# A change to a kernel

A Trainium2 kernel in Tile. Each change is traced through the code before it is run; then its result is given, and at the end why.

## The inputs

From the reference program:

~~~python
D_MODEL = 1024
BATCH = 1
SEQ = 1024
DEPTH = 1
HEAD_DIM = 64
N_HEADS = 4
BRANCH_W = N_HEADS * HEAD_DIM
N_BRANCH = 4
Q_BLOCK = 128
CMP_BLOCK = 32
SEL_BLOCK = 64
SEL_TOPK = 16
NSA_WINDOW = 512
SWA_WINDOW = 128
SWA_KV_HEADS = 2
RET_CHUNK = 128
RMS_EPS = 1e-6
LN_EPS = 1e-5
NEG_INF = -1e30
TINY = 1e-30
FORCED_SCORE = 1e4
IN_WIDTHS = (
    BRANCH_W, 6 * HEAD_DIM, 3 * N_HEADS, BRANCH_W,
    BRANCH_W, SWA_KV_HEADS * HEAD_DIM, SWA_KV_HEADS * HEAD_DIM, BRANCH_W,
    BRANCH_W, BRANCH_W, BRANCH_W, BRANCH_W,
    BRANCH_W, BRANCH_W, BRANCH_W, BRANCH_W,
)
IN_W = sum(IN_WIDTHS)
IN_OFFSETS = tuple(int(v) for v in np.cumsum(IN_WIDTHS)[:-1])
D_MIX = D_MODEL
D_CONF = D_MIX // 4
D_ATT = D_MIX // 4
D_SC = D_MIX // 4
D_POOL = D_MIX - D_CONF - D_ATT - D_SC
N_ATT_HEADS = D_ATT // HEAD_DIM
CONF_KERNEL = 31
SC_KERNEL = 3
POOL_WINDOWS = (2, 4, 8, 16)
N_POOL_GROUPS = len(POOL_WINDOWS)
POOL_GROUP_DIM = D_POOL // N_POOL_GROUPS
D_FF = 4 * D_MODEL
def setup_inputs(seed=0):
    out = dict(first_inputs(seed))
    for name, value in second_inputs(seed + 1).items():
        if name != "x":
            out[name + "_2"] = value
    return out
def setup_inputs(seed=0):
    import zlib
    import numpy as np
    out = dict(_drawn_inputs(seed))
    spreads = {}
    factors = {'b_ada': 3.53,
     'norm_g': 3.641,
     'cmp_pos': 8.0,
     'sink': 200.0,
     'b_forget_2': 8.0,
     'conf_ln_g_2': 3.643,
     'conf_ln_b_2': 21.35,
     'pool_scale_2': 2.775,
     'g_ple_pre_2': 5.764}
    for name, (base, spread) in spreads.items():
        noise = np.random.default_rng([zlib.crc32(name.encode()), seed]).standard_normal(out[name].shape)
        drawn = base * np.exp(spread * noise) if base else spread * noise
        out[name] = jnp.asarray(drawn.astype(out[name].dtype))
    for name, factor in factors.items():
        out[name] = (out[name] * factor).astype(out[name].dtype)
    return out
~~~

## The kernel

This version passes the check below. Parts that the changes do not touch are left out, as marked.

~~~python
from contextlib import ExitStack
import numpy as np
import concourse.bass as bass
import concourse.tile as tile
from concourse import mybir
from concourse._compat import with_exitstack
F32 = mybir.dt.float32
F32R = mybir.dt.float32r
AF = mybir.ActivationFunctionType
ALU = mybir.AluOpType
AX = mybir.AxisListType
PSUM = bass.MemoryType.PSUM
DRAM = bass.MemoryType.DRAM
P = 128
S = 1024
D = 1024
NT = S // P
KC = D // P
NEG = -1e30
# ... lines 20 to 26 stand in the diff
    f = np.float32
    p = np.arange(P)[:, None]
    c = {}
    rel = p + 896 - np.arange(1024)[None, :]
    c["trel"] = np.where(rel >= 0, -rel, NEG)
    rel = p + 512 - np.arange(640)[None, :]
    c["wrel"] = np.where((rel >= 0) & (rel < 512), -rel, NEG)
    rel = p + 128 - np.arange(256)[None, :]
    b = np.where((rel >= 0) & (rel < 128), -rel, NEG)
    c["brel"], c["brel2"] = b[:, :128], b[:, 128:]
    t = (np.arange(NT)[None, :, None] * P + p[:, :, None])
    dist = t - (np.arange(32)[None, None, :] * 32 + 31)
    c["crel"] = np.where(dist >= 0, -dist, NEG).reshape(P, 256)
    lg = np.log(f(1.0) - np.asarray(2.0 ** (-5.0 - np.arange(4)), f)).astype(f)
    i = np.arange(P)
    diff = (i[None, :] - i[:, None]).astype(f)
# ... lines 43 to 46 left out
    c["zeta"] = np.repeat(zeta.T, 64, axis=1)
    c["ident"] = np.eye(P)
# ... lines 49 to 59 left out
    for names in (_C1, _C2):
        a = np.concatenate([np.asarray(c[n], f) for n, _ in names], axis=1)
        assert a.shape == (P, sum(k for _, k in names))
        out.append(np.ascontiguousarray(a, f))
    return out
@with_exitstack
def hybrid_then_mix_kernel(ctx: ExitStack, tc, I, c1, c2, out, dbg=None, upto=99):
    nc = tc.nc
    ve, ac, po, pe, sy = nc.vector, nc.scalar, nc.gpsimd, nc.tensor, nc.sync
    dbg = dbg or {}
    main = ctx.enter_context(tc.tile_pool(name="main", bufs=1))
    ps = ctx.enter_context(tc.tile_pool(name="ps", bufs=1, space=PSUM))
    dram = ctx.enter_context(tc.tile_pool(name="dram", bufs=1, space=DRAM))
    NBLK, NW = _T["NBLK"], _T["NW"]
    uid = [0, 0]
    cur = [main]
    def nm(s):
        uid[0] += 1
        return f"{s}_{uid[0]}"
    def blk(dt=F32, shape=(P, 1024)):
        return main.tile(list(shape), dt, name=nm("blk"), tag="blk", bufs=NBLK)
    def tmp(tag, n, bufs=2, dt=F32):
        return cur[0].tile([P, n], dt, name=nm(tag), tag=tag, bufs=bufs)
    def small(n, tag="sm", bufs=12):
        return main.tile([P, n], F32, name=nm(tag), tag=f"{tag}{n}", bufs=bufs)
    def bank(tag, bufs):
        return ps.tile([P, 512], F32, name=nm(tag), tag=tag, bufs=bufs)
    def mmb():
        return bank("mm", _T["MM"])
    def stb():
        return bank("s", _T["SB"])
    def trb():
        return bank("t", _T["TB"])
    def obk():
        return bank("o", _T["OB"])
    stream_pos = {}
    class stream:
        def __init__(self, name, first):
            self.name = name
            stream_pos.setdefault(name, first)
        def __enter__(self):
            if self.name is None:
# ... lines 102 to 104 left out
        def __exit__(self, *a):
            if self.name is None:
# ... lines 107 to 110 left out
    def pick(key, pattern):
        i = turn.get(key, 0)
        turn[key] = i + 1
        return pattern[i % len(pattern)]
    def copy(dst, src, eng, scale=None):
        if eng == "a":
            return ac.activation(dst, src, AF.Copy, scale=1.0 if scale is None else scale)
        if scale is None:
            return ve.tensor_copy(dst, src)
        return ve.tensor_scalar_mul(dst, src, scale)
    def sub_lo(lo, x, hi, eng="v", scale=1.0):
        if eng == "p":
            po.tensor_tensor(lo, x, hi.bitcast(F32), op=ALU.subtract)
        else:
            ve.scalar_tensor_tensor(out=lo, in0=x, scalar=scale, in1=hi.bitcast(F32), op0=ALU.mult, op1=ALU.subtract)
# ... lines 126 to 136 left out
    def split_w(w, raws, per, n, tag, bufs, hieng, loeng):
        for b, raw in raws:
            hi = main.tile([P, per, n], F32R, name=nm("wh"), tag=tag, bufs=bufs or NW)
            lo = main.tile([P, per, n], F32R, name=nm("wl"), tag=tag, bufs=bufs or NW)
# ... lines 141 to 145 left out
    def load_w(srcs, n, kc=KC, per=None, tag="w", bufs=None, hieng=None, loeng=None, dma=None, order=None):
        per = per or min(kc, 1024 // n)
        w = W()
        w.h, w.l, w.per = {}, {}, per
        raws = []
        order = order or range(kc // per)
        for i, b in enumerate(order):
            raw = main.tile([P, per, n], F32, name=nm("wr"), tag=tag, bufs=bufs or NW)
            for src, c0 in srcs:
                (dma or sy).dma_start(raw[:, :, c0:c0 + src.shape[2]], src[:, b * per:(b + 1) * per, :])
            raws.append((b, raw))
            if len(raws) == _T["SG"] or i == len(order) - 1:
                split_w(w, raws, per, n, tag, bufs, hieng, loeng)
                raws = []
        w.hi = lambda k, c0, c1: w.h[k // per][:, k % per, c0:c1]
        w.lo = lambda k, c0, c1: w.l[k // per][:, k % per, c0:c1]
        return w
    def kview(ap):
        return ap.rearrange("(k p) n -> p k n", p=P)
    class A:
        def __init__(self, nk=KC):
            self.nk = nk
            self.h = [[None] * ((nk + 1) // 2) for _ in range(2)]
            self.l = [[None] * ((nk + 1) // 2) for _ in range(2)]
        def alloc(self, half, kp):
            if self.h[half][kp] is not None:
                return
            self.h[half][kp] = blk(F32R, (P, 2, 512))
            self.l[half][kp] = blk(F32R, (P, 2, 512))
        def hi(self, k, half, c0=0, c1=512):
            return self.h[half][k // 2][:, k % 2, c0:c1]
        def lo(self, k, half, c0=0, c1=512):
            return self.l[half][k // 2][:, k % 2, c0:c1]
    def mm3(dst, items):
        n = len(items)
        for i, (sh, sl, mh, ml) in enumerate(items):
            pe.matmul(dst, sh, mh, start=(i == 0), stop=False)
            pe.matmul(dst, sh, ml, start=False, stop=False)
            last = pe.matmul(dst, sl, mh, start=False, stop=(i == n - 1))
        return last
    pend = []
    def later(n, fn):
        pend.append([n, fn])
    convs = []
    def conv_steps(n):
        for _ in range(n):
# ... lines 192 to 196 left out
    def product_done(last):
        conv_steps(_T["CPP"])
        due = []
        for e in pend:
            e[0] -= 1
            if e[0] <= 0:
                due.append(e)
        for e in due:
            pend.remove(e)
            with tc.issue_after(last.ins):
                e[1]()
    def gemm_T(dst, w, c0, a, half, ks=None):
        return mm3(dst, [(w.hi(k, c0, c0 + P), w.lo(k, c0, c0 + P), a.hi(k, half), a.lo(k, half))
                         for k in (ks or range(a.nk))])
    def gemm_N(dst, a, t, w, c0, c1, ks=None):
        half, o = t // 4, (t % 4) * P
        return mm3(dst, [(a.hi(k, half, o, o + P), a.lo(k, half, o, o + P), w.hi(k, c0, c1), w.lo(k, c0, c1))
                  for k in (ks or range(a.nk))])
    def transpose(dst, src, ident):
        pe.transpose(dst, src, ident)
# ... lines 217 to 220 left out
    ident = C2["ident"]
# ... lines 222 to 227 left out
    for _, ap, o, n in vecs:
# ... lines 229 to 236 left out
    for name, _, _, n in vecs:
        V[name] = cols[:, o:o + n]
        o += n
    def rstd_of(dst, ss, n, eps, m=1):
# ... lines 241 to 243 left out
        ac.activation(scr, src, AF.Square, accum_out=dst)
# ... lines 245 to 249 left out
    cur[0] = start.enter_context(tc.tile_pool(name="st", bufs=1))
# ... lines 251 to 269 left out
    def proj(half, early=False):
        if half not in pin:
# ... lines 272 to 302 left out
    def x_norm(half):
        for t in range(4 * half, 4 * half + 4):
            xt = xin[t]
# ... lines 306 to 311 left out
        for kp in range(4):
# ... lines 313 to 327 left out
        dst = xT[half, kp][:, j, :]
        ac.activation(hT.hi(k, half), src, AF.Identity, scale=a_, bias=s_)
        ve.tensor_scalar(dst, src, a_, s_, op0=ALU.mult, op1=ALU.add)
        sub_lo(hT.lo(k, half), dst, hT.hi(k, half), "vp"[j])
    def x_mod(half, kps):
        for kp in kps:
# ... lines 334 to 336 left out
    def wcols(c0, n=256, **kw):
# ... lines 338 to 342 left out
    ve.scalar_tensor_tensor(out=sc[:], in0=sc[:], scalar=1.0, in1=V["c"], op0=ALU.add, op1=ALU.mult)
# ... lines 344 to 348 left out
    def ada(c0, n, new_u, new_w, dma, side=(), new_t=None):
# ... lines 350 to 370 left out
    def ada_cols(c0):
        us = ada(c0, 256, st_tile("adau", 6, [256]), st_tile("wada", _T["WB"], [4, 256]), load, _T["PEA"], st_tile("adat", 2, [256]))
# ... lines 373 to 390 left out
        elif c in "01" and int(c) < _T["PS"]:
# ... lines 392 to 401 left out
    for kp in range(4):
        if kp in _T["FW"]:
# ... lines 404 to 420 left out
        for q in range(4):
            w, c = first_w[q // 2], q % 2 * P
            for k in (2 * kp, 2 * kp + 1):
                wh, wl, ah, al = w.hi(k, c, c + P), w.lo(k, c, c + P), hT.hi(k, 0), hT.lo(k, 0)
# ... lines 425 to 460 left out
        for half in range(2):
            z_half(a, w, half, evac, ms)
    def z_half(a, w, half, evac, ms=(0, 1)):
        for m in ms:
            b = mmb()
            last = gemm_T(b[:], w, m * P, a, half)
# ... lines 467 to 476 left out
    class Y:
# ... lines 478 to 482 left out
        def hi(self, k, half, c0=0, c1=512):
            return self.h[k][:, half * 512 + c0:half * 512 + c1]
        def lo(self, k, half, c0=0, c1=512):
            return self.l[k][:, half * 512 + c0:half * 512 + c1]
# ... lines 487 to 505 left out
        for _ in range(n):
# ... lines 507 to 509 left out
    def pre(n=1):
        for b_, g in pre_todo[:n]:
            wm = kview(I["w_merge"][0, b_])
            w = load_w([(wm[:, :, g * 256:(g + 1) * 256], 0)], 256)
            for half in range(2):
                for m in range(2):
                    b = mmb()
                    last = gemm_T(b[:], w, m * P, hT, half)
# ... lines 518 to 520 left out
                    d = dram.tile([P, 512], F32, name=nm("pre"), tag=nm("pre"), bufs=1)
# ... lines 522 to 525 left out
    def branch_d():
        qT, kT = [blk(), blk()], [blk(), blk()]
        for half in range(2):
            if half:
# ... lines 530 to 532 left out
                cur[0] = att1.enter_context(tc.tile_pool(name="att1", bufs=1))
# ... lines 534 to 548 left out
        ac.activation(g2, g2, AF.Tanh, scale=0.5)
        ve.tensor_scalar(g2, g2, 0.5, 0.5, op0=ALU.mult, op1=ALU.add)
# ... lines 551 to 578 left out
                    (po if _T["QXP"] else ve).tensor_tensor(qx[:, p * P:(p + 1) * P], qT[p][:, cs], C1["xi"][:, p * P:(p + 1) * P], op=ALU.mult)
# ... lines 580 to 626 left out
    def q_stack(tiles, b, half, scales):
        cs = slice(half * 512, (half + 1) * 512)
        for hh in range(2):
            r, x_ = slice(hh * 64, hh * 64 + 64), slice(64 - hh * 64, 128 - hh * 64)
# ... lines 631 to 637 left out
    def k_stack(kh, kl, b, half):
        cs = slice(half * 512, (half + 1) * 512)
        for hh in range(2):
            r, x_ = slice(hh * 64, hh * 64 + 64), slice(64 - hh * 64, 128 - hh * 64)
# ... lines 642 to 644 left out
    def k_dup(kh, kl, b, half, r):
        cs = slice(half * 512, (half + 1) * 512)
        x_ = slice(64 - r.start, 128 - r.start)
# ... lines 648 to 650 left out
    def scores(qs, kh, kl, i, lo, diag=None):
        n = i - lo + 1
        for c0 in range(0, n, 4):
# ... lines 654 to 658 left out
            last = diag is not None and c0 + w // P == n
# ... lines 660 to 663 left out
    def pv(dst, Pm, n, lo, v, start=True, stop=True):
        for c0 in range(0, n, 4):
# ... lines 666 to 670 left out
            t3 = tp[:, :w * P].rearrange("p (j q) -> p j q", q=P)
# ... lines 672 to 684 left out
    def softmax_pair(i, lo, qs, kh, kl, bias, slopes, heads, sink=None, weight=None, diag=None, new=None, norm=None):
# ... lines 686 to 718 left out
    class Vals:
        def __init__(self, nh, spare=0):
            self.nh = nh
            self.per = 8 // nh
            shape = (P, self.per, nh, 2, 64)
            self.t = [cur[0].tile(list(shape), F32R, name=nm("cst"), tag="cst", bufs=2) if k < spare else blk(F32R, shape)
                      for k in range(NT // self.per)]
        def put(self, t, src, scale):
            d = self.t[t // self.per][:, t % self.per]
            s3 = src.rearrange("p (h c) -> p h c", c=64)
# ... lines 729 to 732 left out
    def to_tokens(vT):
        v = Vals(2)
        for c0 in range(0, NT, 4):
# ... lines 736 to 739 left out
            s3 = tp[:].rearrange("p (h c) -> p h c", c=64)
# ... lines 741 to 746 left out
        for half in range(2):
# ... lines 748 to 764 left out
    def branch_b():
# ... lines 766 to 780 left out
        def tile_of(p, i, qs):
            kh, kl = kd[p]
            o_ = obk()
            lo = max(0, i - 1)
# ... lines 785 to 790 left out
        return attend(y, lambda p: q_pair(908, p), tile_of, _T["FB"])
    def branch_a():
# ... lines 793 to 797 left out
        tp = trb()
# ... lines 799 to 820 left out
        for j, src in enumerate((kc2, vc2)):
# ... lines 822 to 827 left out
        ve.scalar_tensor_tensor(out=h2, in0=t[:64, :64], scalar=1.0, in1=hid[0:64, :64], op0=ALU.add, op1=ALU.mult)
# ... lines 829 to 857 left out
        def tile_of(p, i, qs):
# ... lines 859 to 891 left out
            lo = max(0, i - 4)
# ... lines 893 to 901 left out
        return attend(y, lambda p: q_pair(0, p), tile_of, _T["FA"])
    def branch_c():
# ... lines 904 to 920 left out
        def tile_of(p, i, ops):
# ... lines 922 to 924 left out
            for hh in range(2):
                f = cur[0].tile([P, 1024], F32, name=nm("Pm"), tag="Pm", bufs=_T["PM"])
                be = cur[0].tile([P, 1024], F32, name=nm("Pm"), tag="Pm", bufs=_T["PM"])
                for b, o, wd in scores(qs[hh], kh[hh], kl[hh], i, 0):
                    ac.activation(f[:, o:o + wd], b[:, :wd], AF.Sigmoid, scale=-1.0)
                    ac.activation(be[:, o:o + wd], b[:, :wd], AF.Sigmoid)
                for tl, fv in ((f, 1.0), (be, 0.0)):
                    po.affine_select(out=tl[:, n - P:n], in_=tl[:, n - P:n], pattern=[[-1, P]], compare_op=ALU.is_gt,
                                     fill=fv, base=0, channel_multiplier=1)
                ve.tensor_tensor_scan(out=f[:, n - 1::-1], data0=f[:, n - 1::-1], data1=f[:, n - 1::-1], initial=1.0,
                                      op0=ALU.mult, op1=ALU.min)
                (ve if hh else po).tensor_tensor(be[:, :n - 1], be[:, :n - 1], f[:, 1:n], op=ALU.mult)
                pv(o_[:, hh * 256:(hh + 1) * 256], be, i + 1, 0, v[0].at(2 * p + hh))
            y.put(p, i, o_)
        return attend(y, setup, tile_of, _T["FC"])
    acc_d = [[[dram.tile([P, 512], F32, name=f"acc{b}_{m}_{q}", tag=f"acc{b}_{m}_{q}", bufs=1) for q in range(2)]
              for m in range(KC)] for b in range(3)]
    gT = A()
    def merge(bi, y, step):
        wm = kview(I["w_merge"][0, bi])
        wb = kview(I["w_br"][0, bi])
        wbr = [None]
        def group(g):
            w = None
            if (bi, 2 * g, 0) not in pre_d:
                w = load_w([(wm[:, :, g * 256:(g + 1) * 256], 0)], 256)
            if g % 2 == 0:
                wbr[0] = load_w([(wb[:, :, g * 256:(g + 2) * 256], 0)], 512, kc=2, tag="w")
            for half in range(2):
                for m in range(2):
                    k = 2 * g + m
                    acc = tmp("acc", 512)
                    if step:
                        sy.dma_start(acc[:], acc_d[step - 1][k][half][:])
                    t = tmp("tz", 512)
                    if w is None:
                        sy.dma_start(t[:], pre_d[bi, k, half][:])
                    else:
                        gp = mmb()
                        gemm_T(gp[:], w, m * P, hT, half)
                        with stream(_T["STE"], -10000000):
                            ac.activation(t[:], gp[:], AF.Tanh, scale=0.5)
                    bp = mmb()
                    gemm_T(bp[:], wbr[0], (g % 2) * 256 + m * P, y, half)
                    with stream(_T["STE"], -10000000):
                        if step == 0:
                            ve.scalar_tensor_tensor(out=acc[:], in0=t[:], scalar=1.0, in1=bp[:], op0=ALU.add, op1=ALU.mult)
                        else:
                            ve.scalar_tensor_tensor(out=t[:], in0=t[:], scalar=1.0, in1=bp[:], op0=ALU.add, op1=ALU.mult)
                            po.tensor_tensor(acc[:], t[:], acc[:], op=ALU.add)
                        if step == 3:
                            if m == 0:
                                gT.alloc(half, g)
                            copy(gT.hi(k, half), acc[:], "a", 0.5)
                            sub_lo(gT.lo(k, half), acc[:], gT.hi(k, half), "v", 0.5)
                        else:
                            sy.dma_start(acc_d[step][k][half][:], acc[:])
        for g in range(4):
            fillers.append(lambda g=g: group(g))
    gate = main.tile([P, 8, 12], F32, name="agate", tag="agate", bufs=1)
    yd = branch_d()
    if _T["AG"] == 2:
        ada_gate()
    if "b" not in str(_T["FD"]):
        ada_gate_sum()
    for pq in range(2):
        for hf in range(2):
            dump(f"yd_{pq}_{hf}", yd.hi(pq, hf).bitcast(F32))
# ... lines 993 to 997 left out
    for pq in range(2):
        for hf in range(2):
            dump(f"ya_{pq}_{hf}", ya.hi(pq, hf).bitcast(F32))
    if upto <= 3:
        return
    merge(0, ya, 1)
    yc = branch_c()
    fill(4)
    for pq in range(2):
        for hf in range(2):
            dump(f"yc_{pq}_{hf}", yc.hi(pq, hf).bitcast(F32))
    merge(2, yc, 2)
    yb = branch_b()
    fill(4)
    merge(1, yb, 3)
    fill(4)
    for k in range(8):
        for hf in range(2):
            dump(f"mg_{k}_{hf}", gT.hi(k, hf).bitcast(F32))
# ... lines 1017 to 1022 stand in the diff
        half, o = t // 4, (t % 4) * P
        if t % 4 == 0:
            for kp in range(4):
                dst.alloc(half, kp)
        for g in range(2):
            tp = trb()
            for q in range(4):
                transpose(tp[:, q * P:(q + 1) * P], xn[:, (4 * g + q) * P:(4 * g + q + 1) * P], ident)
            for kp in (2 * g, 2 * g + 1):
                src = tp[:, (kp - 2 * g) * 256:(kp - 2 * g) * 256 + 256].rearrange("p (k t) -> p k t", k=2)
                copy(dst.h[half][kp][:, :, o:o + P], src, "a")
                sub_lo(dst.l[half][kp][:, :, o:o + P], src, dst.h[half][kp][:, :, o:o + P], "v")
    def ot(n=1024, bufs=3, tag="ot"):
        return cur[0].tile([P, n], F32, name=nm(tag), tag=f"{tag}{n}", bufs=bufs)
    def pre_norm(src, gb, scr):
        ss = small(1)
        sumsq(ss[:], src, scr)
        r = small(1)
        rstd_of(r[:], ss[:], D, 1e-6)
        ve.scalar_tensor_tensor(out=scr, in0=src, scalar=r[:, 0:1], in1=gb, op0=ALU.mult, op1=ALU.mult)
        return scr
    def half_w(w_ap, n, in_blk, order=None):
        return load_w([(w_ap[:, :, n * 512:(n + 1) * 512], 0)], 512, order=order, **(dict(tag="blk", bufs=NBLK) if in_blk else {}))
    def out_phase(a, w, evac0, finish, ks=None, early=()):
        for t in range(NT):
            for n in range(t in early, 2):
                m = mmb()
                last = gemm_N(m[:], a, t, w[n], 0, 512, ks)
                evac0(t, n, m)
# ... lines 1052 to 1058 stand in the diff
    row = {}
    def bcast(ap):
        t = ot(1024, 3, "gb")
        ac.dma_start(t[:], ap)
        return t
    gb = bcast(gate_d[:])
    fg = bcast(I["final_g"].rearrange("(o n) -> o n", o=1).to_broadcast([P, 1024]))
    gp = bcast(I["g_mix_pre_2"].to_broadcast([P, 1024]))
    def evac_out1(t, n, m):
        cs = slice(n * 512, (n + 1) * 512)
        if n == 0:
            xt[t] = ot(1024, 2, "xt")
            sy.dma_start(xt[t][:], x[t * P:(t + 1) * P, :])
            row[t] = ot(1024, 2, "row")
        r = row[t][:, cs]
        ve.tensor_mul(r, m[:], gb[:, cs])
        po.tensor_tensor(r, xt[t][:, cs], r, op=ALU.add)
        sumsq(ssq[t][:, n:n + 1], r, xt[t][:, cs])
    def finish_out1(t):
# ... lines 1078 to 1081 left out
        X = row[t]
        ve.scalar_tensor_tensor(out=X[:], in0=X[:], scalar=r[:, 0:1], in1=fg[:], op0=ALU.mult, op1=ALU.mult)
        sy.dma_start(x2_d[t][:], X[:])
        if "x2" in dbg:
            sy.dma_start(dbg["x2"][t * P:(t + 1) * P, :], X[:])
        xn = pre_norm(X[:], gp[:], ot(1024, 2, "xn")[:])
        later(3, lambda: to_T(hT2, t, xn))
    w_o = kview(I["w_out"][0])
    out_phase(gT, [half_w(w_o, 0, False), half_w(w_o, 1, True)], evac_out1, finish_out1)
    w_in2 = kview(I["w_in_2"][0])
    mix = A()
    def wcols2(*c):
        n = 256 // len(c)
        return load_w([(w_in2[:, :, a:a + n], i * n) for i, a in enumerate(c)], 256)
    def conf_group(m):
        u, w = blk(), wcols2(m * P, 256 + m * P)
        def evac(b, j, half):
            cs = slice(half * 512, (half + 1) * 512)
            if j == 0:
                copy(u[:, cs], b[:], "v")
            else:
                t = tmp("tz", 512)
                ac.activation(t[:], b[:], AF.Tanh, scale=0.5)
                ve.scalar_tensor_tensor(out=u[:, cs], in0=t[:], scalar=1.0, in1=u[:, cs], op0=ALU.add, op1=ALU.mult)
# ... lines 1106 to 1116 left out
    ac.dma_start(dw_r[:], I["w_conf_dw_2"][0])
    sc_r = blk(F32, (3, 256))
    ac.dma_start(sc_r[:], I["w_sc_2"][0])
    dwc = main.tile([P, 2, 34], F32, name="dwc", tag="dwc", bufs=1)
    for m in range(2):
        tp = trb()
        transpose(tp[:, :31], dw_r[:, m * P:(m + 1) * P], ident[:31, :31])
        transpose(tp[:, 31:34], sc_r[:, m * P:(m + 1) * P], ident[:3, :3])
        ve.tensor_scalar_mul(dwc[:, m, 0:31], tp[:, 0:31], 0.5)
        ve.tensor_copy(dwc[:, m, 31:34], tp[:, 31:34])
    def tap(acc, u, l, w, first, c0=0, c1=S):
        if first:
            ve.tensor_scalar_mul(acc[:, c0:c1], u[:, c0:c1], w)
        else:
            c = max(c0, l)
            ve.scalar_tensor_tensor(out=acc[:, c:c1], in0=u[:, c - l:c1 - l], scalar=w, in1=acc[:, c:c1], op0=ALU.mult, op1=ALU.add)
    us, accs = [], [blk(), blk()]
    def conv(m, half):
        for l in range(31):
            tap(accs[m], us[m], l, dwc[:, m, 30 - l:31 - l], l == 0, half * 512, half * 512 + 512)
            yield
    first, conf_evac = [], []
    for m in range(2):
        u, w, evac = conf_group(m)
        us.append(u)
        first.append(w)
        conf_evac.append(evac)
        z_half(hT2, w, 0, evac)
        convs.append(conv(m, 0))
# ... lines 1146 to 1150 left out
    ph = ctx.enter_context(ExitStack())
    cur[0] = ph.enter_context(tc.tile_pool(name="att2", bufs=1))
    def xb(dt=F32, shape=(P, 1024)):
        return cur[0].tile(list(shape), dt, name=nm("xb"), tag="xb", bufs=2)
# ... lines 1155 to 1168 left out
    ve.scalar_tensor_tensor(out=fe[:], in0=f2, scalar=-1.0, in1=f2, op0=ALU.mult, op1=ALU.min)
    ac.activation(fe[:], fe[:], AF.Exp)
    ac.activation(fe[:], fe[:], AF.Ln, bias=1.0)
    ve.scalar_tensor_tensor(out=f2, in0=f2, scalar=0.0, in1=fe[:], op0=ALU.min, op1=ALU.subtract)
    cF, lf, on = [cur[0].tile([4, 1024], F32, name=nm("Pm"), tag="Pm", bufs=_T["PM"]) for _ in range(3)]
    po.memset(on[:], 1.0)
    for g in range(2):
        tp = trb()
# ... lines 1177 to 1179 left out
    ve.tensor_tensor_scan(out=cF[:], data0=on[:], data1=lf[:], initial=0.0, op0=ALU.mult, op1=ALU.add)
# ... lines 1181 to 1204 left out
    def conf_rest():
        wp = W()
        raw = main.tile([P, 2, 256], F32, name=nm("wr"), tag="w", bufs=NW)
        hi, lo = [cur[0].tile([P, 2, 256], F32R, name=nm("wp"), tag="wp", bufs=2) for _ in range(2)]
# ... lines 1209 to 1211 left out
        wp.hi = lambda k, c0, c1: hi[:, k, c0:c1]
        wp.lo = lambda k, c0, c1: lo[:, k, c0:c1]
        sa = A(2)
        for half in range(2):
# ... lines 1216 to 1253 left out
        for half in halves:
# ... lines 1255 to 1258 left out
    def short_conv(m):
        if True:
# ... lines 1261 to 1268 left out
            z_group(hT2, load_w([(w_in2[:, :, 1540 + m * P:1540 + (m + 1) * P], 0)], 128),
# ... lines 1270 to 1274 left out
    def pooling():
        bd = cur[0].tile([P, 2, P], F32, name="bd", tag="bd", bufs=1)
        po.memset(bd[:], 0.0)
        for g in range(4):
            r = slice((g % 2) * 64, (g % 2) * 64 + 64)
            ac.dma_start(bd[r, g // 2, r], I["w_pool_2"][0, g])
        gs = [blk(), blk()]
        z_group(hT2, wcols2(2052), lambda b, m, half: copy(gs[m][:, half * 512:(half + 1) * 512], b[:], "a"))
        for m in range(2):
            g = gs[m]
            s0, s1 = g, blk()
            steps = (1, 2) if m == 0 else (1, 2, 4, 8)
            def shift_add(eng, dst, src, l, r=slice(0, P)):
                eng.tensor_tensor(dst[r, l:], src[r, :S - l], src[r, l:], op=ALU.add)
                copy(dst[r, :l], src[r, :l], "v")
            s2 = blk()
            shift_add(po, s1, g, 1)
            if m == 0:
                lo_, hi_ = slice(0, 64), slice(64, 128)
                shift_add(po, s2, s1, 2, hi_)
                ve.tensor_copy(s2[lo_, :], s1[lo_, :])
                fin, fre = s2, s1
            else:
                lo_, hi_ = slice(0, 64), slice(64, 128)
                shift_add(po, s2, s1, 2)
                shift_add(po, s1, s2, 4)
                shift_add(po, s2, s1, 8, hi_)
                ve.tensor_copy(s2[lo_, :], s1[lo_, :])
                fin, fre = s2, s1
            ve.scalar_tensor_tensor(out=fre[:, 16:], in0=fin[:, 16:], scalar=C2["invw"][:, m:m + 1], in1=g[:, 16:],
                                    op0=ALU.mult, op1=ALU.subtract)
            ve.tensor_mul(fre[:, :16], fin[:, :16], C2["icnt"][:, m * 16:(m + 1) * 16])
            ve.tensor_sub(fre[:, :16], fre[:, :16], g[:, :16])
            for half in range(2):
                cs = slice(half * 512, (half + 1) * 512)
                b = mmb()
                pe.matmul(b[:], bd[:, m, :], fre[:, cs], start=True, stop=True)
                ac.activation(fin[:, cs], b[:], AF.Copy, scale=V["pool_scale"][:, m:m + 1])
            y32[6 + m] = fin
    def second_qk():
        qk1, w, evac = qk_group(1)
        z_group(hT2, w, evac)
        qk.append(qk1)
    gains = []
    def load_gains():
        for name in ("g_mix_post_2", "g_mlp_pre_2"):
            gains.append(row_bcast(I[name].to_broadcast([P, 1024]), 1024))
    def out_early():
        for t in range(NT // 2):
            m = mmb()
            gemm_N(m[:], mix, t, w_half[0], 0, 512, ks_o)
# ... lines 1326 to 1329 left out
            ve.tensor_mul(early[t], m[:], gains[0][:, :512])
            yield
    steps = dict(A=attention(0), B=attention(1), c=conf_rest(), e=out_early())
    works = dict(g=load_gains, s0=lambda: short_conv(0), s1=lambda: short_conv(1), t=lambda: conv_steps(140), q=second_qk, p=pooling)
# ... lines 1334 to 1339 left out
    w_o = kview(I["w_out_2"][0])
    w_half, ks_o = [None, None], [2 * b + j for b in _T["KS"] for j in range(2)]
    ssq_all = main.tile([P, 2 * NT], F32, name="ssr", tag="ssr", bufs=1)
    ssq2 = [ssq_all[:, 2 * t:2 * t + 2] for t in range(NT)]
    early = {}
    def out_weights():
        w_half[0] = half_w(w_o, 0, False, _T["KS"])
    works["w"] = out_weights
    for n in _T["WORK"].split():
        for _ in range(int(n[1:]) if n[0] in "ABce" and n[1:] else 1):
            works[n[0] if n[0] in steps else n]()
        conv_steps(_T["CS"] if n[0] in "A" else 0)
    for k in range(8):
        for hf in range(2):
            dump(f"{('conf', 'att', 'sc', 'pool')[k // 2]}_{k % 2}_{hf}", mix.hi(k, hf).bitcast(F32))
    ph.close()
    uid[1] = 0
# ... lines 1357 to 1362 stand in the diff
    gpost, gpre = gains
    def evac_out2(t, n, m):
        cs = slice(n * 512, (n + 1) * 512)
        if n == 0 or t in early:
            row[t] = ot(1024, 2, "row")
            xt[t] = ot(1024, 2, "xt")
            sy.dma_start(xt[t][:], x2_d[t][:])
        scr = ot(512, 2, "scr")
        sumsq(ssq[t][:, n:n + 1], m[:], scr[:])
        ve.tensor_mul(row[t][:, cs], m[:], gpost[:, cs])
    def finish_out2(t):
        s_ = small(1)
        ve.tensor_add(s_[:], ssq[t][:, 0:1], ssq[t][:, 1:2])
        r = small(1)
        rstd_of(r[:], s_[:], D, 1e-6)
        X = xt[t]
        for c0, c1, src in [(0, 512, early[t]), (512, 1024, row[t][:, 512:])] if t in early else [(0, 1024, row[t][:])]:
            ve.scalar_tensor_tensor(out=X[:, c0:c1], in0=src, scalar=r[:, 0:1], in1=X[:, c0:c1], op0=ALU.mult, op1=ALU.add)
        sy.dma_start(h2_d[t][:], X[:])
# ... lines 1382 to 1470 stand in the diff
        if j == 0:
            row[t] = blk()
            xt[t] = blk()
            sy.dma_start(xt[t][:], proj_d[t][:])
        r = row[t][:, cs]
        e = xt[t][:, cs]
        ac.activation(r, m, AF.Tanh, scale=0.5)
        ve.scalar_tensor_tensor(out=r, in0=r, scalar=1.0, in1=e, op0=ALU.add, op1=ALU.mult)
        sumsq(ssq[t][:, j:j + 1], r, e)
        (po if _T["PLP"][j] == "p" else ve).tensor_tensor(r, r, lpost[:, cs], op=ALU.mult)
    def finish_ple(t):
        n = len(pieces(t))
        s_ = small(1)
        ve.tensor_tensor(s_[:], ssq[t][:, 0:1], ssq[t][:, 1:2], op=ALU.add)
        if n == 3:
            ve.tensor_tensor(s_[:], s_[:], ssq[t][:, 2:3], op=ALU.add)
        r = small(1)
        rstd_of(r[:], s_[:], D, 1e-6)
        for c0 in (0, 512):
            cs = slice(c0, c0 + 512)
# ... lines 1491 to 1498 stand in the diff
            evac_ple(t, j, c0, c1, m[:, :c1 - c0])
            product_done(last)
        finish_ple(t)
    ph.close()
_INS = ["x", "c", "w_ada", "b_ada", "norm_g", "w_in", "cmp_pos", "cmp_w1", "cmp_w2", "sink", "w_merge", "w_br", "w_out",
        "final_g", "p_2", "g_mix_pre_2", "w_in_2", "b_forget_2", "w_conf_dw_2", "conf_ln_g_2", "conf_ln_b_2",
        "w_conf_pw_2", "w_sc_2", "w_pool_2", "pool_scale_2", "w_out_2", "g_mix_post_2", "g_mlp_pre_2", "w_up_2",
        "w_down_2", "g_mlp_post_2", "g_ple_pre_2", "w_ple_gate_2", "w_ple_proj_2", "g_ple_post_2"]
def kernel(**inputs):
    import concourse.bacc as _bacc
    from concourse.bass_utils import run_bass_kernel_spmd as _run
    nc = _bacc.Bacc("TRN2", target_bir_lowering=False, num_devices=1)
    arrays, aps = {}, {}
    data = {name: np.ascontiguousarray(inputs[name]) for name in _INS}
    data["const_1"], data["const_2"] = _shape_constants()
    for name, a in data.items():
        arrays[f"in_{name}_dram"] = a
        aps[name] = nc.dram_tensor(f"in_{name}_dram", a.shape, mybir.dt.from_np(a.dtype), kind="ExternalInput").ap()
# ... lines 1517 to 1521 left out
~~~

## The check

Each version is built for the chip and then run in the instruction-level simulator with its race detector on. The run must end, and the outputs must be finite and agree with the reference within bounds. A version can fail by a data race, a semaphore race, a deadlock, NaN or inf, wrong values, a read of memory that it has not written, or a refusal by the build. The simulator fills memory that was never written with NaN and refuses most reads of bytes that still belong to an earlier tile. Tile gives a tile its slot at its first write; tiles of one tag take their slots in the order in which the code first writes them, while other ready work may be reordered; a deadlock over slots is found when the kernel is built.

## Change 1, to the kernel above

~~~diff
--- before.py
+++ after.py
@@ -20,7 +20,7 @@
 LOW = -3e38
 SLOPES = [2.0 ** -2, 2.0 ** -4, 2.0 ** -6, 2.0 ** -8]
 QS = 0.125
-_T = dict(STA='s', XN1=0, PWT=1, PO='0x1', PO2={}, PS=2, PSX=0, PSE='a', PB=99, PEA=(0, 1, 4), WB=8, XL=3, CLO='p', STE=None, STW=None, ST1='b', ST2='b', PLP='pvv', WLO2='p', QXP=1, LW='vp', LM=4, FD={0: 'g', 1: 'b', 6: 'g'}, FW=(0, 2), AG=0, PREO=(0, 2, 1), PMB=0, PWB=1, PM=3, SG=2, FA={(0, 2): 'g', (0, 3): 'mmm', (0, 7): 'qm', (1, 0): 'gg', (1, 6): 'gz'}, FB={(0, 3): 'm', (0, 7): 'qm', (1, 3): 'm', (1, 5): 'z', (1, 7): 'm'}, FC={(0, 3): 'mm', (0, 7): 'q', (1, 3): 'zm', (1, 6): 'm'}, NORM='v', NORM2='v', CS=8, MM=2, SB=2, TB=3, OB=1, WHI='aaav', WLO='pv', PTH='a', NW=9, NBLK=31, PTB=2, XN=1, AS=(2, 4, 6, 7), CPP=2, CALT=1, WORK='s0 A A A A A A A A s1 q t B c B B c c B p w B 5 6b c c c 4 0a 1a g 6a 7 3a 2 e e c c c B e B c B 1b e 0b 3b', KS=(2, 0, 3, 1))
+_T = dict(STA='s', XN1=0, PWT=1, PO='0x1', PO2={}, PS=2, PSX=0, PSE='a', PB=99, PEA=(0, 1, 4), WB=8, XL=3, CLO='p', STE=None, STW=None, ST1='b', ST2='b', PLP='pvv', WLO2='p', QXP=1, LW='vp', LEAD=4, FD={0: 'g', 1: 'b', 6: 'g'}, FW=(0, 2), AG=0, PREO=(0, 2, 1), PMB=0, PWB=1, PM=3, SG=2, FA={(0, 2): 'g', (0, 3): 'mmm', (0, 7): 'qm', (1, 0): 'gg', (1, 6): 'gz'}, FB={(0, 3): 'm', (0, 7): 'qm', (1, 3): 'm', (1, 5): 'z', (1, 7): 'm'}, FC={(0, 3): 'mm', (0, 7): 'q', (1, 3): 'zm', (1, 6): 'm'}, NORM='v', NORM2='v', CS=8, MM=2, SB=2, TB=3, OB=1, WHI='aaav', WLO='pv', PTH='a', NW=9, NBLK=31, PTB=2, XN=1, AS=(2, 4, 6, 7), CPP=2, CALT=1, WORK='s0 A A A A A A A A s1 q t B c B B c c B p w B 5 6b c c c 4 0a 1a g 6a 7 3a 2 e e c c c B e B c B 1b e 0b 3b', KS=(2, 0, 3, 1))
 _C1 = [("trel", 1024), ("wrel", 640), ("crel", 256), ("brel", 128), ("brel2", 128), ("dm", 512), ("xi", 256), ("zeta", 256)]
 _C2 = [("ident", 128), ("causal", 128), ("nsl", 4), ("isl", 4), ("valid", 1), ("gch", 2), ("invw", 2), ("icnt", 32), ("neg1", 2)]
 def _shape_constants():
@@ -1017,6 +1017,7 @@
     if upto <= 4:
         return
     att1.close()
+    xn_d = [dram.tile([P, 1024], F32, name=f"xn_{t}", tag=f"xn_{t}", bufs=1) for t in range(NT)]
     x2_d = [dram.tile([P, 1024], F32, name=f"x2_{t}", tag=f"x2_{t}", bufs=1) for t in range(NT)]
     h2_d = [dram.tile([P, 1024], F32, name=f"h2_{t}", tag=f"h2_{t}", bufs=1) for t in range(NT)]
     def to_T(dst, t, xn):
@@ -1052,7 +1053,7 @@
                 product_done(last)
             finish(t)
     hT2 = A()
-    xt = {}
+    xt, xns = {}, {}
     ph = ctx.enter_context(ExitStack())
     cur[0] = ph.enter_context(tc.tile_pool(name="out1", bufs=1))
     ssq = [cur[0].tile([P, 2], F32, name=f"ssq{t}", tag=f"ssq{t}", bufs=1) for t in range(NT)]
@@ -1357,6 +1358,8 @@
     if upto <= 6:
         return
     hn = A()
+    mlp = ctx.enter_context(ExitStack())
+    keep = mlp.enter_context(tc.tile_pool(name="keep", bufs=1))
     ph = ctx.enter_context(ExitStack())
     cur[0] = ph.enter_context(tc.tile_pool(name="out2", bufs=1))
     ssq = ssq2
@@ -1382,89 +1385,279 @@
         if "h2" in dbg:
             sy.dma_start(dbg["h2"][t * P:(t + 1) * P, :], X[:])
         xn = pre_norm(X[:], gpre[:], ot(1024, 2, "xn")[:])
-        later(3, lambda: to_T(hn, t, xn))
+        xns[t] = xn
+        if t < NT - 2:
+            sy.dma_start(xn_d[t][:], xn)
+        if t < 4:
+            later(3, lambda: to_T(hn, t, xn))
     out_phase(mix, [w_half[0] or half_w(w_o, 0, False, _T["KS"]), half_w(w_o, 1, True, _T["KS"])], evac_out2, finish_out2,
               ks_o, early)
     w_up, w_down = kview(I["w_up_2"][0]), kview(I["w_down_2"][0])
-    def up_start(f):
-        return A(4), [load_w([(w_up[:, :, f * 512 + g * 256:f * 512 + (g + 1) * 256], 0)], 256) for g in range(2)]
-    def up_part(up, w, half, g):
-        up.alloc(half, g)
-        for m in range(2):
-            b = mmb()
-            last = gemm_T(b[:], w[g], m * P, hn, half)
-            r = blk(F32, (P, 512))
-            ac.activation(r[:], b[:], AF.Relu)
-            ac.activation(r[:], r[:], AF.Square)
-            k = 2 * g + m
-            copy(up.hi(k, half), r[:], "v")
-            sub_lo(up.lo(k, half), r[:], up.hi(k, half), "v")
-            product_done(last)
-    up, w = up_start(0)
-    for g in range(2):
-        up_part(up, w, 0, g)
+    NG = 16
+    mlp_o = {i: [dram.tile([P, 2, 512], F32, name=f"s{i}_{q}", tag=f"s{i}_{q}", bufs=1) for q in range(NG // 2)]
+             for i in ("a11", "a12", "a22", "s1", "s2", "s3", "s4")}
+    def chunks(hi, lo):
+        return lambda k: (hi[k // 2][:, k % 2, :], lo[k // 2][:, k % 2, :])
+    def product(dst, w, x, first):
+        for k in range(4):
+            (wh, wl), (xh, xl) = w(k), x(k)
+            pe.matmul(dst, wh, xh, start=first and k == 0, stop=False, skip_group_check=True)
+            pe.matmul(dst, wh, xl, start=False, stop=False, skip_group_check=True)
+            last = pe.matmul(dst, wl, xh, start=False, stop=k == 3, skip_group_check=True)
+        return last
+    def t_pair(t):
+        o = t * P
+        if t + 4 < NT - 2:
+            xb = main.tile([P, 1024], F32, name=nm("wr"), tag="w", bufs=NW)
+            ac.dma_start(xb[:], xn_d[t + 4][:])
+        else:
+            xb = xns[t + 4]
+        xa = ot(1024, 2, "xt")
+        ac.dma_start(xa[:], xn_d[t][:])
+        d, e = ot(1024, 2, "row"), ot(1024, 2, "row")
+        k1, k2 = slice(0, 512), slice(512, 1024)
+        ve.tensor_tensor(d[:, k1], xb[:, k1], xa[:, k1], op=ALU.subtract)
+        ve.tensor_tensor(e[:, k1], xb[:, k2], d[:, k1], op=ALU.subtract)
+        ve.tensor_tensor(d[:, k2], xb[:, k2], xb[:, k1], op=ALU.subtract)
+        ve.tensor_tensor(e[:, k2], xa[:, k2], e[:, k1], op=ALU.subtract)
+        for name, src in (("t1", d[:, k1]), ("b22", xb[:, k2]), ("t2", e[:, k1]), ("t3", d[:, k2]), ("t4", e[:, k2])):
+            if name not in parts:
+                parts[name] = [[blk(F32R, (P, 2, 512)) for _ in range(2)] for _ in range(2)]
+            hi, lo = parts[name]
+            tp = trb()
+            for q in range(4):
+                transpose(tp[:, q * P:(q + 1) * P], src[:, q * P:(q + 1) * P], ident)
+            for kp in range(2):
+                s3 = tp[:, kp * 256:kp * 256 + 256].rearrange("p (k t) -> p k t", k=2)
+                copy(hi[kp][:, :, o:o + P], s3, "a")
+                sub_lo(lo[kp][:, :, o:o + P], s3, hi[kp][:, :, o:o + P], "v")
+    parts = {}
+    def right(name):
+        if name in ("b11", "b21"):
+            k0 = 4 * (name == "b21")
+            return lambda k: (hn.hi(k0 + k, 0), hn.lo(k0 + k, 0))
+        return chunks(*parts[name])
+    def up_p1(pa, a, wa):
+        last = product(a[:], lambda k: wa(k), right("b11"), True)
+        copy(pa[:, 0], a[:], "a")
+        product_done(last)
+    def relu2(x):
+        ac.activation(x, x, AF.Square)
+    def up_p2(pa, a, wa):
+        last = product(a[:], lambda k: wa(4 + k), right("b21"), False)
+        ac.activation(pa[:, 1], a[:], AF.Relu)
+        relu2(pa[:, 1])
+        product_done(last)
+    def up_tile():
+        return keep.tile([P, 2, 512], F32, name=nm("pa"), tag="pa", bufs=4)
+    lead = []
+    for g in range(_T["LEAD"]):
+        w = load_w([(w_up[:, :, g * P:(g + 1) * P], 0)], P)
+        pa, a = up_tile(), mmb()
+        wa = lambda k, w=w: (w.hi(k, 0, P), w.lo(k, 0, P))
+        up_p1(pa, a, wa)
+        if g == 0:
+            for t in range(3):
+                t_pair(t)
+        up_p2(pa, a, wa)
+        if g == 1:
+            t_pair(3)
+        lead.append(pa)
     assert not pend
     ph.close()
     if upto <= 7:
         return
     ph = ctx.enter_context(ExitStack())
+    cur[0] = ph.enter_context(tc.tile_pool(name="up", bufs=1))
+    def wslot(shape, dt=F32R):
+        return main.tile([P] + list(shape), dt, name=nm("wh"), tag="w", bufs=NW)
+    def up_group(g):
+        rf = cur[0].tile([P, 8, 256], F32, name=nm("wu"), tag="wu", bufs=2)
+        for fh in range(2):
+            c0 = fh * 2048 + g * P
+            sy.dma_start(rf[:, :, fh * P:(fh + 1) * P], w_up[:, :, c0:c0 + P])
+        a11, a12, a21, a22 = rf[:, :4, :P], rf[:, 4:, :P], rf[:, :4, P:], rf[:, 4:, P:]
+        f23, f14 = wslot((2, 4, P), F32), wslot((2, 4, P), F32)
+        ve.tensor_tensor(f14[:, 0], a21, a22, op=ALU.add)
+        ve.tensor_tensor(f23[:, 0], f14[:, 0], a11, op=ALU.subtract)
+        ve.tensor_tensor(f23[:, 1], a11, a21, op=ALU.subtract)
+        ve.tensor_tensor(f14[:, 1], a12, f23[:, 0], op=ALU.subtract)
+        if g >= len(lead):
+            ha, la = wslot((8, P)), wslot((8, P))
+            copy(ha[:], rf[:, :, :P], "a")
+            sub_lo(la[:], rf[:, :, :P], ha[:])
+            wa = lambda k: (ha[:, k], la[:, k])
+            pa, a = up_tile(), mmb()
+            up_p1(pa, a, wa)
+        else:
+            pa = lead[g]
+        h23, s23 = wslot((2, 4, P)), wslot((2, 4, P))
+        copy(h23[:], f23[:], "a")
+        sub_lo(s23[:], f23[:], h23[:])
+        b, c = stb(), trb()
+        ub = blk(F32, (P, 2, 512))
+        last = product(b[:], lambda k: (h23[:, 0, k], s23[:, 0, k]), right("t2"), True)
+        ve.tensor_tensor(ub[:, 0], b[:], pa[:, 0], op=ALU.add)
+        product_done(last)
+        if g >= len(lead):
+            up_p2(pa, a, wa)
+        last = product(b[:], lambda k: (h23[:, 1, k], s23[:, 1, k]), right("t3"), False)
+        ve.tensor_tensor(ub[:, 1], b[:], pa[:, 0], op=ALU.add)
+        product_done(last)
+        h14, s14 = wslot((2, 4, P)), wslot((2, 4, P))
+        copy(h14[:], f14[:], "a")
+        sub_lo(s14[:], f14[:], h14[:])
+        last = product(c[:], lambda k: (h14[:, 0, k], s14[:, 0, k]), right("t1"), True)
+        ve.tensor_tensor(ub[:, 1], c[:], ub[:, 1], op=ALU.add)
+        product_done(last)
+        h22 = wslot((2, 4, P))
+        copy(h22[:, 0], a22, "a")
+        sub_lo(h22[:, 1], a22, h22[:, 0])
+        last = product(b[:], lambda k: (h22[:, 0, k], h22[:, 1, k]), right("t4"), False)
+        ve.tensor_tensor(pa[:, 0], b[:], pa[:, 0], op=ALU.add)
+        product_done(last)
+        last = product(c[:], lambda k: (h14[:, 1, k], s14[:, 1, k]), right("b22"), False)
+        ve.tensor_tensor(ub[:, 0], c[:], ub[:, 0], op=ALU.add)
+        product_done(last)
+        for x_ in (ub[:, 1], pa[:, 0], ub[:, 0]):
+            ac.activation(x_, x_, AF.Relu)
+            relu2(x_)
+        us = [cur[0].tile([P, 512], F32, name=nm("us"), tag="us", bufs=6) for _ in range(3)]
+        po.tensor_tensor(us[0][:], ub[:, 0], ub[:, 1], op=ALU.add)
+        po.tensor_tensor(us[1][:], us[0][:], pa[:, 1], op=ALU.subtract)
+        po.tensor_tensor(us[2][:], pa[:, 0], us[1][:], op=ALU.subtract)
+        po.tensor_tensor(ub[:, 0], pa[:, 1], ub[:, 0], op=ALU.subtract)
+        for name, src in (("a11", pa[:, 1]), ("a22", ub[:, 1]), ("s1", us[0][:]), ("s2", us[1][:]), ("a12", pa[:, 0]),
+                          ("s4", us[2][:]), ("s3", ub[:, 0])):
+            sy.dma_start(mlp_o[name][g // 2][:, g % 2, :], src)
+    for g in range(NG):
+        up_group(g)
+    ph.close()
+    mlp.close()
+    ph = ctx.enter_context(ExitStack())
     cur[0] = ph.enter_context(tc.tile_pool(name="mlp", bufs=1))
     def ple_weights(n):
         return half_w(kview(I["w_ple_gate_2"][0]), n, n == 0)
     def bcast2(ap):
-        t = ot(1024, 2, "gb")
+        t = blk()
         ac.dma_start(t[:], ap)
         return t
-    acc = [None] * NT
+    acc = [ot(1024, 8, "acc") for _ in range(NT)]
     hg = A()
-    mpost = bcast2(I["g_mlp_post_2"].to_broadcast([P, 1024]))
-    ppre = bcast2(I["g_ple_pre_2"].to_broadcast([P, 1024]))
-    FB = 8
-    def finish_mlp(t):
+    gains = {}
+    def finish_mlp(t, after):
+        if not gains:
+            gains["post"] = bcast2(I["g_mlp_post_2"].to_broadcast([P, 1024]))
+            gains["pre"] = bcast2(I["g_ple_pre_2"].to_broadcast([P, 1024]))
         X = blk()
         sy.dma_start(X[:], h2_d[t][:])
         ss = small(1)
         sumsq(ss[:], acc[t][:], ot(1024, 1, "scr")[:])
         w = blk()
-        po.tensor_tensor(w[:], acc[t][:], mpost[:], op=ALU.mult)
+        po.tensor_tensor(w[:], acc[t][:], gains["post"][:], op=ALU.mult)
         r = small(1)
         rstd_of(r[:], ss[:], D, 1e-6)
         ve.scalar_tensor_tensor(out=acc[t][:], in0=w[:], scalar=r[:, 0:1], in1=X[:], op0=ALU.mult, op1=ALU.add)
         if "h3" in dbg:
             sy.dma_start(dbg["h3"][t * P:(t + 1) * P, :], acc[t][:])
-        xn = pre_norm(acc[t][:], ppre[:], X[:])
-        later(_T["LM"], lambda: to_T(hg, t, xn))
-    for f in range(FB):
-        if f:
-            up, w = up_start(f)
-            for g in range(2):
-                for half in range(2):
-                    up_part(up, w, half, g)
+        xn = pre_norm(acc[t][:], gains["pre"][:], X[:])
+        later(after, lambda: to_T(hg, t, xn))
+    n1, n2 = slice(0, 512), slice(512, 1024)
+    order = (("a11", "b11"), ("s2", "t2"), ("s3", "t3"), ("a22", "t4"), ("s1", "t1"), ("s4", "b22"), ("a12", "b21"))
+    def add(dst, a, b, op=ALU.add):
+        ve.tensor_tensor(dst, a, b, op=op)
+    def evac_down(stage, i, b, j):
+        lo_, hi_ = acc[j], acc[j + 4]
+        c11, c12, c21, c22 = lo_[:, n1], lo_[:, n2], hi_[:, n1], hi_[:, n2]
+        if stage == 0:
+            if i == 0:
+                copy(c11, b, "a")
+            elif i == 1:
+                add(c12, b, c11)
+            elif i == 2:
+                add(c22, b, c12)
+            elif i == 3:
+                add(c21, b, c22)
+            elif i == 4:
+                add(c22, b, c22)
+                add(c12, b, c12)
+            elif i == 5:
+                add(c12, b, c12)
+            else:
+                add(c11, b, c11)
+            return
+        if i == 0:
+            run[j] = cur[0].tile([P, 512], F32, name=nm("run"), tag="run", bufs=4)
+            copy(run[j][:], b, "a")
+            add(c11, b, c11)
+        elif i == 1:
+            add(run[j][:], b, run[j][:])
+            add(c12, run[j][:], c12)
+        elif i == 2:
+            add(run[j][:], b, run[j][:])
+            add(c22, run[j][:], c22)
+            add(c21, run[j][:], c21)
+        elif i == 3:
+            add(c21, b, c21)
+        elif i == 4:
+            add(c22, b, c22)
+            add(c12, b, c12)
+        elif i == 5:
+            add(c12, b, c12)
         else:
-            for g in range(2):
-                up_part(up, w, 1, g)
-        if f == FB - 1:
-            w_ple = ple_weights(0)
-        ws = [None, None]
-        order = [(n, t) for n in range(2) for t in range(NT)] if f < FB - 1 else [(n, t) for t in range(NT) for n in range(2)]
-        for n, t in order:
-            if ws[n] is None:
-                ws[n] = load_w([(w_down[:, 4 * f:4 * f + 4, n * 512:(n + 1) * 512], 0)], 512, kc=4)
-            b = mmb()
-            last = gemm_N(b[:], up, t, ws[n], 0, 512)
-            cs = slice(n * 512, (n + 1) * 512)
-            if f == 0:
-                if acc[t] is None:
-                    acc[t] = ot(1024, 8, "acc")
-                copy(acc[t][:, cs], b[:], "v")
-            else:
-                ve.tensor_add(acc[t][:, cs], acc[t][:, cs], b[:])
+            add(c11, b, c11)
+    run = {}
+    w_ple = [None, None]
+    for stage in range(2):
+        raws, ts = {}, {}
+        for fh, nh in ((0, 0), (0, 1), (1, 1), (1, 0)):
+            for q in range(4):
+                r = blk(F32, (P, 2, 512))
+                k0 = fh * 16 + stage * 8 + 2 * q
+                sy.dma_start(r[:], w_down[:, k0:k0 + 2, nh * 512:(nh + 1) * 512])
+                raws[fh, nh, q] = r
+        for i, (sn, tn) in enumerate(order):
+            if stage == 1 and i == 5:
+                w_ple[0] = ple_weights(0)
+            banks = [mmb(), mmb(), stb(), stb()] if i % 2 == 0 else [trb(), trb(), trb(), obk()]
+            for q in range(4):
+                b11, b12, b22, b21 = (raws[k + (q,)] for k in ((0, 0), (0, 1), (1, 1), (1, 0)))
+                if i == 1:
+                    t1, t2 = blk(F32, (P, 2, 512)), blk(F32, (P, 2, 512))
+                    add(t1[:], b12[:], b11[:], ALU.subtract)
+                    add(t2[:], b22[:], t1[:], ALU.subtract)
+                    add(b12[:], b22[:], b12[:], ALU.subtract)
+                    ts["t1", q], ts["t2", q], ts["t3", q] = t1, t2, b12
+                elif i == 3:
+                    add(ts["t2", q][:], b21[:], ts["t2", q][:], ALU.subtract)
+                    ts["t4", q] = ts["t2", q]
+                T = {"b11": b11, "b22": b22, "b21": b21}.get(tn) or ts[tn, q]
+                S_ = blk(F32, (P, 2, 512))
+                sy.dma_start(S_[:], mlp_o[sn][stage * 4 + q][:])
+                sh, sl, th, tl = (wslot((2, 512)) for _ in range(4))
+                copy(sh[:], S_[:], "a")
+                copy(th[:], T[:], "a")
+                sub_lo(sl[:], S_[:], sh[:])
+                sub_lo(tl[:], T[:], th[:])
+                for c in range(2):
+                    first, stop = q == 0 and c == 0, q == 3 and c == 1
+                    for j in range(4):
+                        ts_ = slice(j * P, (j + 1) * P)
+                        d = banks[j][:]
+                        pe.matmul(d, sh[:, c, ts_], th[:, c, :], start=first, stop=False)
+                        pe.matmul(d, sh[:, c, ts_], tl[:, c, :], start=False, stop=False)
+                        last = pe.matmul(d, sl[:, c, ts_], th[:, c, :], start=False, stop=stop)
+            for j in range(4):
+                evac_down(stage, i, banks[j][:], j)
             product_done(last)
-            if f == FB - 1 and n == 1:
-                finish_mlp(t)
+            if stage == 1 and i == 4:
+                for t in range(4, 8):
+                    finish_mlp(t, 1)
+    for t in range(4):
+        finish_mlp(t, 2 + t)
     lpost = bcast2(I["g_ple_post_2"].to_broadcast([P, 1024]))
     ssq = [cur[0].tile([P, 3], F32, name=f"sst{t}", tag=f"sst{t}", bufs=1) for t in range(NT)]
-    last_t = NT - 1
+    last_t = 3
     pieces = lambda t: [(0, 512), (512, 768), (768, 1024)] if t == last_t else [(0, 512), (512, 1024)]
     def evac_ple(t, j, c0, c1, m):
         cs = slice(c0, c1)
@@ -1491,8 +1684,8 @@
             rw = row[t][:, cs]
             ve.scalar_tensor_tensor(out=rw, in0=rw, scalar=r[:, 0:1], in1=acc[t][:, cs], op0=ALU.mult, op1=ALU.add)
             sy.dma_start(out[t * P:(t + 1) * P, cs], rw)
-    w_ple = [w_ple, ple_weights(1)]
-    for t in range(NT):
+    w_ple[1] = ple_weights(1)
+    for t in (4, 5, 6, 7, 0, 1, 2, 3):
         for j, (c0, c1) in enumerate(pieces(t)):
             m = mmb()
             last = gemm_N(m[:, :c1 - c0], hg, t, w_ple[c0 // 512], c0 % 512, c0 % 512 + c1 - c0)
~~~

### Trace

1. Hunks in order.
 - `_T`: `LM=4` becomes `LEAD=4`.
 - New DRAM tiles `xn_d[0..7]`; new dict `xns`.
 - New pool `keep` opened under `out2`.
 - `finish_out2`: `xn` kept and stored to `xn_d` for t<6; `to_T(hn, ...)` only for t<4.
 - `up_start`/`up_part` replaced by a seven-product block scheme: `t_pair` (tags `w`, `xt`, `row`, `t`, `blk`), `up_p1`/`up_p2` (bank `mm`, tag `pa`), `up_group` (tags `wu`, `w`, `us`, `blk`, banks `s`, `t`), DRAM tiles `mlp_o`.
 - Down product over two stages, seven products each, four banks per product; `evac_down` into `acc` and `run`.
 - `finish_mlp` takes a delay; gains move to `blk`; the last loop runs tokens 4..7 then 0..3, with `last_t = 3`.

2. Do the up operands form a correct scheme? `rf[:, :4, :P]` is k half 0, f half 0 = A11; `rf[:, 4:, :P]` = A12; the second half gives A21, A22. `f14[:,0]`=A21+A22=S1, `f23[:,0]`=S1−A11=S2, `f23[:,1]`=A11−A21=S3, `f14[:,1]`=A12−S2=S4. In `t_pair`, xa is token tile t and xb is t+4, so `d[:,k1]`=B12−B11=T1, `e[:,k1]`=B22−T1=T2, `d[:,k2]`=B22−B12=T3, `e[:,k2]`=B21−T2=T4 with reversed sign. Thus C21 needs plus A22·T4.

3. Accumulation in `up_group`. `pa[:,0]`=M1. Bank b: S2T2, so `ub[:,0]`=M1+M6. Then b gains S3T3, so `ub[:,1]`=M1+M6+M7. c=S1T1 makes `ub[:,1]`=C22. b gains A22T4, so `pa[:,0]`=C21. c gains S4B22, so `ub[:,0]`=C12. `up_p2` adds A12B21 to bank a, giving C11 in `pa[:,1]`, and does not touch `pa[:,0]`. Every sum matches.

4. Does continuing a bank with `start=False` after an intermediate read keep the sum? The Trainium skill's PSUM page says a synchronised read mid-group is allowed and that, transposes of 1- or 2-byte elements apart, bits clear only on a `first_mm` over the bank. The reads and later writes are ordered by Tile's dependencies. `stop` is set on k==3 before each read, and `skip_group_check=True` is passed. Each vector add has one PSUM input only. Closed.

5. Down operands. A here is the transpose: A11=C11 (`pa[:,1]`), A12=C21 (`pa[:,0]`), A21=C12 (`ub[:,0]`), A22=C22 (`ub[:,1]`). `us[0]`=A21+A22, `us[1]`=that−A11, `us[2]`=A12−S2, and `ub[:,0]`=A11−A21. The GpSimd operands are all SBUF. The in-place write to `ub[:,0]` follows its read by `us[0]`. The DMA list names agree.

6. Indices. Group g covers rows `fh*2048+g*P`, chunk fh·16+g. Stage s, q reads `mlp_o[sn][s*4+q]`, groups 8s+2q and +1; weights start at `fh*16+stage*8+2*q`. First trip: group 0, chunk 0 and 16. Middle, stage 1 q=0: `mlp_o[..][4]`, groups 8 and 9, chunks 8 and 24. Last, stage 1 q=3: groups 14, 15 with chunks 14, 15 and 30, 31. All DRAM halves are written before use.

7. `evac_down`. Stage 0: c11=M1; c12=M1+M6; c22=that+M7; c21=that+M4; then M5 to c22 and c12, M3 to c12, M2 to c11. Stage 1 builds M1, M1+M6, M1+M6+M7 in `run` and adds each. c21 and c22 are complete after i=4, which is where `finish_mlp` runs for 4..7. Rows 0..3 wait until i=6. At i=1 t1 is made before `b12` is overwritten with T3, and b12 is not read afterwards as itself. `ts["t2", q]` becomes T4 at i=3, after T2's use at i=1. Closed.

8. Who writes `xn` bytes before they are read? `xn_d` is stored for t=0..5. `t_pair` loads xn_d[0..3] as xa, and xn_d[4], xn_d[5] as xb for t=0,1; t=2,3 use `xns[6]`, `xns[7]`. Tag `xn` has two slots, whose last two tiles are 6 and 7. `t_pair(3)` runs before `ph.close()`. Closed.

9. Is hn half 0 complete before the first lead product? to_T(3) falls due three products after tile 3; tiles 4..7 supply at least four. `assert not pend` holds. Half 1 of hn is never read: `right` uses half 0 only, and B12 reaches the products only inside T1, T2, T3.

10. Slots of `w` (9). A group writes f14, f23, ha, la, h23, s23, h14, s14, h22: exactly nine. Could the group starve itself? No tenth tile is needed within it, and the next group's first, f14, can take the place of a released one. Groups 0..3 use seven, since the lead supplies pa. Lead: three weight tiles per trip plus two xb tiles; each later one waits only on earlier work. Down: four per q, two rounds fit in nine.

11. Slots of `pa` (4). Lead holds four tiles. Groups 0..3 consume them; group 4's `up_p1` takes group 0's slot once its stores and sums are done, all earlier work. Closed.

12. Slots of `blk` (31). Up: hn half 0 is 8, parts 5·4=20, leaving 3 for `ub`. Down: 16 raws + 8 (t1, t2) = 24, leaving 7 for S_. Stage 1 after i=4: b22 and b21 8, gains 2, X 4, then weight hi/lo 8 = 22, with raws, w and S_ transient in 9. To_T of 4..7 after i=5 needs 8 more: 30 before b22 frees. Last phase: weights 8, hg half 1 8, lpost 1, X 4, row/xt of tile 4 2 = 23, plus hg half 0 8 = 31. Tight, yet `finish_ple(4)` does not depend on hg half 0, so row and xt would free regardless. No cycle.

13. PSUM tags. Even products take mm 2 + s 2, odd take t 3 + o 1, exactly the eight banks. to_T for 4..7 comes due at the i=5 `product_done`, after the odd banks' evacuation; i=6 uses the other four. Closed.

14. PLE order. to_T(0..3) have delays 2..5, all within the first five of the eight products on tiles 4..7, so hg half 0 is written before token 0. hg half 1 is allocated at t=4, since `t % 4 == 0`.

15. SBUF pools near the limit? Old mlp: acc 32 + gb 8 + scr 4 = 44 KiB plus `sst`. New: out2 28 + keep 16 = 44; up: wu 16 + us 12 + keep 16 = 44; mlp: acc 32 + scr 4 + run 8 = 44 plus the same `sst`. No growth against the passing peak. Pools close in LIFO order.

16. Precision: each operand still has hi and lo parts with three products, and the sums are fp32. The extra additions cost a few roundings, far from visible faults. `_T["LM"]` has no remaining printed use; left-out lines cannot be checked. `.get(tn) or ts[...]` evaluates `ts` only if a tile is falsy, which nothing printed suggests.

17. No fault was found. The riskiest access is hg half 0's allocation, which fills the 31 `blk` slots; `finish_ple(t)`, independent of it, closes that. The next risk is the continued bank in `product`, closed by the single `start=first and k == 0`. The forecast is a pass.

Verdict before the run: it passes the check (chance of passing: 82 in 100).

### Result

The version passed the check. It also gave the right result on a Trainium2 chip.

## Why change 1 passed

A near version deadlocked:

~~~text
DeadlockException: Deadlock detected!
Tile xn_2869_14818 (needed by I-14819, InstDMACopy from kernel.py::1412) is waiting for a slot of tag 'xn1024' of pool 'out2' (bufs=2); all of that tag's slots are held by xn_2850_14661, xn_2861_14734.
Tile xt_2907_14948 (needed by I-14949, InstDMACopy from kernel.py::1416) is waiting for a slot of tag 'xt1024' of pool 'out2' (bufs=2); all of that tag's slots are held by xt_2870_14820, xt_2899_14895.
If the tiles on a line above must be live at the same time, raise bufs= for their tag or give some of them another tag.
  line 1714, in kernel: with tile.TileContext(nc, schedule_with_timeline_sim=True) as tc:
~~~

From that version to this one (the hunks that bear on the fault; 5 others are left out):

~~~diff
--- before.py
+++ after.py
@@ -1409,5 +1409,5 @@
         o = t * P
         if t + 4 < NT - 2:
-            xb = ot(1024, 2, "xn")
+            xb = main.tile([P, 1024], F32, name=nm("wr"), tag="w", bufs=NW)
             ac.dma_start(xb[:], xn_d[t + 4][:])
         else:
~~~

The place most likely to break is the operand load in `t_pair`. Tag `xn` has two slots (`ot(1024, 2, "xn")`). Since `xns[t] = xn`, tiles 6 and 7 stay live there until `t_pair(2)` and `t_pair(3)` have read them. `t_pair(0)` and `t_pair(1)` need their own `xb` first, reloaded from `xn_d[4]` and `xn_d[5]`. This version takes it from the nine-slot tag `w`: `xb = main.tile([P, 1024], F32, name=nm("wr"), tag="w", bufs=NW)`.

The near version wrote `xb = ot(1024, 2, "xn")`. The message says `xn_2869_14818` waits while `xn_2850_14661` and `xn_2861_14734` hold both slots; its line 1412 is the load of `xb` in the hunk above, and `nm` counts up in code order, so these are `t_pair(0)`'s `xb` and the `xn` of tiles 6 and 7. The second line, `xt_2907_14948` waiting behind `xt_2870_14820` and `xt_2899_14895`, is `t_pair(2)`'s `xa` (line 1416) behind those of pairs 0 and 1, which cannot finish without `xb`. So the readers that would free `xn` wait on pairs that wait for `xn`.

The rule: by the check's text, tiles of one tag are first written in code order, and a slot frees only after its holder's last use, which for these `xn` tiles is a read. With `xb` in `w`, each pair waits only on earlier work. The block algebra and the continued PSUM groups also hold.

The trace in hindsight. The forecast was right. Step 8 decided it: t=2,3 read `xns[6]`, `xns[7]`, and they are the last two tiles of the two-slot tag `xn`. Step 10 adds that the two `xb` tiles go to `w`, where "each later one waits only on earlier work". Neither step says outright that an `xb` in `xn` would close a cycle, and step 17 ranks the `blk` slots of hg half 0 as the riskiest instead. Two steps hold a false sentence, though neither bears on the result. Step 9 says that B12 reaches the products only inside T1, T2 and T3, but `e[:, k2]` is B21−T2, so T4 carries it too. Step 16 says that `ts` is evaluated only if a tile is falsy, but `.get(tn)` gives None for t1 to t4, so `ts` is read in those four products. The pass settles the tight slot counts of steps 10 and 12 as far as the build goes, and the precision doubt of step 16. Whether anything still reads `LM` rests on left-out lines, and the run bears out that nothing does; the `product_done(last)` call in `out_phase` that step 9 relies on is printed in the diff.

To carry over. When a change keeps the last tiles of a small tag alive for later readers, check that no earlier step in code order asks that same tag for a new tile before those readers run.
